# Extra TensorE filler matmuls inside each step of the delta-rule phase, written to an unused part of the PSUM banks for values and state

A Trainium2 kernel in raw Bass, reviewed for correctness before it was run.

## The reference

~~~python
import math
import jax, jax.numpy as jnp
from jax import lax
import numpy as np
D_MODEL = 1024
BATCH = 1
SEQ = 256
DEPTH = 1
DEC_BATCH = 1
DEC_SEQ = 1024
PAST_LEN = 128
A_HEADS = 8
A_HEAD_DIM = 64
A_WIDTH = A_HEADS * A_HEAD_DIM
A_CONV = 5
A_CHUNK = 64
B_GROUPS = ((128, 1), (512, 4), (2048, 16))
B_HEADS_PER_GROUP = 4
B_HEADS = B_HEADS_PER_GROUP * len(B_GROUPS)
B_HEAD_DIM = 64
B_WIDTH = B_HEADS * B_HEAD_DIM
B_OUT_WIDTH = B_HEADS_PER_GROUP * B_HEAD_DIM
B_BLOCK = 64
N_EXPERTS = 16
D_EXPERT = 1024
CAPACITY_FACTOR = 2
EPS = 1e-6
NEG = -1e30
SPLIT_POINTS = (3 * A_WIDTH,
                4 * A_WIDTH,
                4 * A_WIDTH + 2 * A_HEADS,
                4 * A_WIDTH + 4 * A_HEADS,
                4 * A_WIDTH + 4 * A_HEADS + 3 * B_WIDTH)
IN_WIDTH = 4 * A_WIDTH + 4 * A_HEADS + 3 * B_WIDTH + 2 * D_MODEL
kernel_name = "hybrid_deltanet_dilated_attn_ec_moe_encoder"
def rmsnorm(x, g):
    xf = x.astype(jnp.float32)
    y = xf * lax.rsqrt(jnp.mean(xf * xf, axis=-1, keepdims=True) + EPS)
    return (y * g.astype(jnp.float32)).astype(x.dtype)
def l2norm(x):
    xf = x.astype(jnp.float32)
    return xf * lax.rsqrt(jnp.sum(xf * xf, axis=-1, keepdims=True) + EPS)
def alibi_slopes():
    return jnp.asarray(2.0 ** (-8.0 * np.arange(1, B_HEADS + 1) / B_HEADS), dtype=jnp.float32)
def centred_depthwise_conv(x, w):
    c = x.shape[-1]
    pad = (A_CONV - 1) // 2
    return lax.conv_general_dilated(x, w.astype(x.dtype)[:, None, :], window_strides=(1,),
                                    padding=[(pad, pad)], dimension_numbers=('NWC', 'WIO', 'NWC'),
                                    feature_group_count=c)
def gated_delta_chunked(q, k, v, g, beta):
    bn, s, h, dk = q.shape
    dv = v.shape[-1]
    n = s // A_CHUNK
    f32 = jnp.float32
    def to_chunks(t):
        return t.astype(f32).reshape(bn, n, A_CHUNK, h, -1).transpose(1, 0, 3, 2, 4)
    qc = to_chunks(q) * (dk ** -0.5)
    kc, vc = to_chunks(k), to_chunks(v)
    gc = g.astype(f32).reshape(bn, n, A_CHUNK, h).transpose(1, 0, 3, 2)
    bc = beta.astype(f32).reshape(bn, n, A_CHUNK, h).transpose(1, 0, 3, 2)
    gcum = jnp.cumsum(gc, axis=-1)
    idx = jnp.arange(A_CHUNK)
    causal = idx[:, None] >= idx[None, :]
    strict = idx[:, None] > idx[None, :]
    decay = jnp.where(causal, jnp.exp(jnp.minimum(gcum[..., :, None] - gcum[..., None, :], 0.0)), 0.0)
    kb = kc * bc[..., None]
    lower = jnp.where(strict, jnp.einsum('nbhcd,nbhed->nbhce', kb, kc) * decay, 0.0)
    tmat = lower + jnp.eye(A_CHUNK, dtype=f32)
    rhs = jnp.concatenate([vc * bc[..., None], kb * jnp.exp(gcum)[..., None]], axis=-1)
    sol = lax.linalg.triangular_solve(tmat, rhs, left_side=True, lower=True, unit_diagonal=True)
    u, w = sol[..., :dv], sol[..., dv:]
    attn_intra = jnp.where(causal, jnp.einsum('nbhcd,nbhed->nbhce', qc, kc) * decay, 0.0)
    def step(state, inp):
        q_i, k_i, u_i, w_i, a_i, g_i = inp
        v_new = u_i - jnp.einsum('bhcd,bhdv->bhcv', w_i, state)
        o = (jnp.einsum('bhcd,bhdv->bhcv', q_i * jnp.exp(g_i)[..., None], state)
             + jnp.einsum('bhce,bhev->bhcv', a_i, v_new))
        g_last = g_i[..., -1]
        state = (state * jnp.exp(g_last)[..., None, None]
                 + jnp.einsum('bhcd,bhcv->bhdv', k_i * jnp.exp(g_last[..., None] - g_i)[..., None], v_new))
        return state, o
    state0 = jnp.zeros((bn, h, dk, dv), f32)
    _, o = lax.scan(step, state0, (qc, kc, u, w, attn_intra, gcum))
    return o.transpose(1, 0, 3, 2, 4).reshape(bn, s, h, dv)
def dilated_window_attention(q, k, v, window, dilation, slopes):
    bn, s, h, dh = q.shape
    side = window // (2 * dilation)
    length = s // dilation
    nb = -(-length // B_BLOCK)
    lp = nb * B_BLOCK
    bd = bn * dilation
    def to_phases(t):
        t = t.astype(jnp.float32).reshape(bn, length, dilation, h, dh).transpose(0, 2, 1, 3, 4)
        return jnp.pad(t.reshape(bd, length, h, dh), ((0, 0), (0, lp - length), (0, 0), (0, 0)))
    def neighbours(t):
        tb = jnp.pad(t, ((0, 0), (B_BLOCK, B_BLOCK), (0, 0), (0, 0))).reshape(bd, nb + 2, B_BLOCK, h, dh)
        return jnp.concatenate([tb[:, :-2], tb[:, 1:-1], tb[:, 2:]], axis=2)
    qb = to_phases(q).reshape(bd, nb, B_BLOCK, h, dh)
    kb = neighbours(to_phases(k))
    vb = neighbours(to_phases(v))
    qpos = jnp.arange(nb)[:, None] * B_BLOCK + jnp.arange(B_BLOCK)[None, :]
    kpos = (jnp.arange(nb)[:, None] - 1) * B_BLOCK + jnp.arange(3 * B_BLOCK)[None, :]
    delta = kpos[:, None, :] - qpos[:, :, None]
    valid = (jnp.abs(delta) <= side) & (kpos[:, None, :] >= 0) & (kpos[:, None, :] < length)
    dist = (jnp.abs(delta) * dilation).astype(jnp.float32)
    scores = (jnp.einsum('bnqhd,bnkhd->bhnqk', qb, kb) * (dh ** -0.5)
              - slopes[:, None, None, None] * dist)
    scores = jnp.where(valid, scores, NEG)
    lse = jax.nn.logsumexp(scores, axis=-1)
    p = jnp.exp(scores - lse[..., None])
    o = jnp.einsum('bhnqk,bnkhd->bnqhd', p, vb).reshape(bd, lp, h, dh)[:, :length]
    lse = lse.transpose(0, 2, 3, 1).reshape(bd, lp, h)[:, :length]
    o = o.reshape(bn, dilation, length, h, dh).transpose(0, 2, 1, 3, 4).reshape(bn, s, h, dh)
    lse = lse.reshape(bn, dilation, length, h).transpose(0, 2, 1, 3).reshape(bn, s, h)
    return o, lse
def token_mixer(hn, w_in, conv_w, a_log, dt_bias, a_norm, w_proj_a, w_proj_b, w_out):
    bn, s, _ = hn.shape
    dt = hn.dtype
    proj = jnp.einsum('bsd,dc->bsc', hn, w_in)
    qkv_a, z, beta_raw, alpha_raw, qkv_b, gates = jnp.split(proj, SPLIT_POINTS, axis=-1)
    qkv_a = jax.nn.silu(centred_depthwise_conv(qkv_a, conv_w))
    qa, ka, va = [t.reshape(bn, s, A_HEADS, A_HEAD_DIM) for t in jnp.split(qkv_a, 3, axis=-1)]
    qa, ka = l2norm(qa), l2norm(ka)
    beta = jax.nn.sigmoid(beta_raw.astype(jnp.float32)).reshape(bn, s, 2, A_HEADS)
    g = (-jnp.exp(a_log.astype(jnp.float32))
         * jax.nn.softplus(alpha_raw.astype(jnp.float32).reshape(bn, s, 2, A_HEADS) + dt_bias.astype(jnp.float32)))
    o_fwd = gated_delta_chunked(qa, ka, va, g[:, :, 0], beta[:, :, 0])
    flip = lambda t: jnp.flip(t, axis=1)
    o_bwd = flip(gated_delta_chunked(flip(qa), flip(ka), flip(va), flip(g[:, :, 1]), flip(beta[:, :, 1])))
    oa = rmsnorm(o_fwd + o_bwd, a_norm) * jax.nn.silu(z.astype(jnp.float32).reshape(bn, s, A_HEADS, A_HEAD_DIM))
    ya = jnp.einsum('bsc,cd->bsd', oa.reshape(bn, s, A_WIDTH).astype(dt), w_proj_a)
    qb, kb, vb = [t.reshape(bn, s, B_HEADS, B_HEAD_DIM) for t in jnp.split(qkv_b, 3, axis=-1)]
    slopes = alibi_slopes()
    outs, lses = [], []
    for gi, (window, dilation) in enumerate(B_GROUPS):
        hs = slice(gi * B_HEADS_PER_GROUP, (gi + 1) * B_HEADS_PER_GROUP)
        o_g, lse_g = dilated_window_attention(qb[:, :, hs], kb[:, :, hs], vb[:, :, hs], window, dilation, slopes[hs])
        outs.append(o_g)
        lses.append(lse_g)
    weights = jax.nn.softmax(jnp.stack(lses, axis=0), axis=0)
    ob = jnp.sum(weights[..., None] * jnp.stack(outs, axis=0), axis=0)
    yb = jnp.einsum('bsc,cd->bsd', ob.reshape(bn, s, B_OUT_WIDTH).astype(dt), w_proj_b)
    gate_a, gate_b = jnp.split(jax.nn.sigmoid(gates), 2, axis=-1)
    return jnp.einsum('bsd,de->bse', gate_a * ya + gate_b * yb, w_out)
def expert_choice_ffn(hn, w_router, w_gate, w_up, w_down):
    bn, s, d = hn.shape
    t = bn * s
    cap = (CAPACITY_FACTOR * t) // N_EXPERTS
    xt = hn.reshape(t, d)
    aff = jax.nn.softmax(jnp.einsum('td,de->te', xt, w_router).astype(jnp.float32), axis=-1)
    gate, idx = lax.top_k(aff.T, cap)
    xe = xt[idx]
    hdn = jax.nn.silu(jnp.einsum('ecd,edf->ecf', xe, w_gate)) * jnp.einsum('ecd,edf->ecf', xe, w_up)
    ye = jnp.einsum('ecf,efd->ecd', hdn, w_down) * gate[..., None].astype(hn.dtype)
    y = jnp.zeros_like(xt).at[idx.reshape(-1)].add(ye.reshape(-1, d))
    return y.reshape(bn, s, d)
def run_trunk(x, norm_mix, w_in, conv_w, a_log, dt_bias, a_norm, w_proj_a, w_proj_b, w_out,
              norm_ffn, w_router, w_gate, w_up, w_down, norm_final):
    for l in range(DEPTH):
        x = x + token_mixer(rmsnorm(x, norm_mix[l]), w_in[l], conv_w[l], a_log[l], dt_bias[l], a_norm[l],
                            w_proj_a[l], w_proj_b[l], w_out[l])
        x = x + expert_choice_ffn(rmsnorm(x, norm_ffn[l]), w_router[l], w_gate[l], w_up[l], w_down[l])
    return rmsnorm(x, norm_final)
def setup_inputs(seed: int = 0) -> dict:
    key = jax.random.key(seed)
    ks = jax.random.split(key, 20)
    f32 = jnp.float32
    nrm = lambda k, shape, scale: jax.random.normal(k, shape, f32) * scale
    dt0 = jnp.exp(jax.random.uniform(ks[6], (DEPTH, 2, A_HEADS), f32, math.log(1e-3), math.log(1e-1)))
    return {
        "x_prompt": nrm(ks[0], (BATCH, SEQ, D_MODEL), 1.0),
        "x_sample": nrm(ks[1], (DEC_BATCH, DEC_SEQ, D_MODEL), 1.0),
        "norm_mix": 1.0 + nrm(ks[2], (DEPTH, D_MODEL), 0.02),
        "w_in": nrm(ks[3], (DEPTH, D_MODEL, IN_WIDTH), D_MODEL ** -0.5),
        "conv_w": nrm(ks[4], (DEPTH, A_CONV, 3 * A_WIDTH), A_CONV ** -0.5),
        "a_log": jnp.log(jax.random.uniform(ks[5], (DEPTH, 2, A_HEADS), f32, 1.0, 16.0)),
        "dt_bias": dt0 + jnp.log(-jnp.expm1(-dt0)),
        "a_norm": 1.0 + nrm(ks[7], (DEPTH, A_HEAD_DIM), 0.02),
        "w_proj_a": nrm(ks[8], (DEPTH, A_WIDTH, D_MODEL), A_WIDTH ** -0.5),
        "w_proj_b": nrm(ks[9], (DEPTH, B_OUT_WIDTH, D_MODEL), B_OUT_WIDTH ** -0.5),
        "w_out": nrm(ks[10], (DEPTH, D_MODEL, D_MODEL), D_MODEL ** -0.5),
        "norm_ffn": 1.0 + nrm(ks[11], (DEPTH, D_MODEL), 0.02),
        "w_router": nrm(ks[12], (DEPTH, D_MODEL, N_EXPERTS), D_MODEL ** -0.5),
        "w_gate": nrm(ks[13], (DEPTH, N_EXPERTS, D_MODEL, D_EXPERT), D_MODEL ** -0.5),
        "w_up": nrm(ks[14], (DEPTH, N_EXPERTS, D_MODEL, D_EXPERT), D_MODEL ** -0.5),
        "w_down": nrm(ks[15], (DEPTH, N_EXPERTS, D_EXPERT, D_MODEL), D_EXPERT ** -0.5),
        "norm_final": 1.0 + nrm(ks[16], (D_MODEL,), 0.02),
    }
def reference(x_prompt, x_sample, norm_mix, w_in, conv_w, a_log, dt_bias, a_norm, w_proj_a, w_proj_b,
              w_out, norm_ffn, w_router, w_gate, w_up, w_down, norm_final):
    y_prompt = run_trunk(x_prompt, norm_mix, w_in, conv_w, a_log, dt_bias, a_norm, w_proj_a, w_proj_b, w_out,
                         norm_ffn, w_router, w_gate, w_up, w_down, norm_final)
    y_sample = run_trunk(x_sample, norm_mix, w_in, conv_w, a_log, dt_bias, a_norm, w_proj_a, w_proj_b, w_out,
                         norm_ffn, w_router, w_gate, w_up, w_down, norm_final)
    return (y_prompt, y_sample)
_drawn_inputs = setup_inputs
def setup_inputs(seed=0):
    import zlib
    import numpy as np
    out = dict(_drawn_inputs(seed))
    spreads = {}
    factors = {'norm_mix': 2.969, 'a_norm': 4.656, 'norm_ffn': 3.375, 'norm_final': 2.861}
    for name, (base, spread) in spreads.items():
        noise = np.random.default_rng([zlib.crc32(name.encode()), seed]).standard_normal(out[name].shape)
        drawn = base * np.exp(spread * noise) if base else spread * noise
        out[name] = __import__('jax').numpy.asarray(drawn.astype(out[name].dtype))
    for name, factor in factors.items():
        out[name] = (out[name] * factor).astype(out[name].dtype)
    return out
~~~

## The kernel before

This version passed the check below.

Parts that the change does not touch are left out, as marked.

~~~python
from contextlib import ExitStack, contextmanager
from dataclasses import dataclass
import numpy as np
import concourse.bass as bass
from concourse import mybir
ALU = mybir.AluOpType
ACT = mybir.ActivationFunctionType
F32 = mybir.dt.float32
U32 = mybir.dt.uint32
AX = mybir.AxisListType
P = 128
D = 1024
KT = D // P
TS, TP = 1024, 256
T = TS + TP
NT = T // P
CHUNKS = ((0, 512), (512, 512), (1024, 256))
CONV = 5
RAW = T + 6
EPS = 1e-6
A_TILES = 12
TOK_COLS = 3360
TOK_BLOCK = 336
TOK_BLOCKS = TOK_COLS // TOK_BLOCK
@contextmanager
def signals(nc):
    held = []
    def signal(name):
        held.append(nc.alloc_semaphore(name))
# ... lines 30 to 33 left out
HEADS, HD = 8, 64
CH = 64
STEPS = T // CH
S_STEPS = TS // CH
# ... lines 38 to 63 left out
LN_AND_EXP = "natural_log_exp_and_others"
CHUNK_TILES = 4
def channel_weights(nc, ctx):
    sb = lambda n, d: ctx.enter_context(nc.sbuf_tensor(n, [P, 2, KT, P], d))
    sem = nc.alloc_semaphore
    return ChannelWeights(sb("ch_w", F32), sb("ch_w_rounded", F32R), sb("ch_w_rest", F32R), [sem(f"ch_w_ready{b}") for b in range(2)], sem("ch_w_rounded"), sem("ch_w_split"),
                          ctx.enter_context(nc.psum_tensor("ch_wide", [P, 2, 2, 512], F32)), sem("ch_proj_done"))
# ... lines 71 to 74 left out
def phase_norm(nc, io, nT, nT_lo, ident, weights, spare):
    with ExitStack() as ctx:
        sb = lambda n, s, d=F32: ctx.enter_context(nc.sbuf_tensor(n, s, d))
        ps = lambda n, s: ctx.enter_context(nc.psum_tensor(n, s, F32))
        sem = ctx.enter_context(signals(nc))
        SPARE_TILES = 3
# ... lines 81 to 89 left out
        GROUPED = [(0,), (1,), *((t, t + 1) for t in range(2, NT, 2))]
# ... lines 91 to 103 left out
        with nc.Block() as block:
# ... lines 105 to 187 left out
            def _(pe):
# ... lines 189 to 194 left out
                AHEAD = 3
# ... lines 196 to 212 left out
CH_TILES = 24
GAP = T + 2
PAD = 64
QK_COLS = PAD + TS + PAD + TP + PAD
GROUPS = (1, 4, 16)
def phase_channels(nc, io, dr, nT, nT_lo, ident, weights, tokens):
    with ExitStack() as ctx:
        sb = lambda n, s, d=F32: ctx.enter_context(nc.sbuf_tensor(n, s, d))
        ps = lambda n, s: ctx.enter_context(nc.psum_tensor(n, s, F32))
# ... lines 222 to 255 left out
        KN_STORES = 4
        def region(b, j):
            return wide[:, b, j, :] if j < 2 else tail[:, 0:CHUNKS[2][1]]
        with nc.Block() as block:
# ... lines 260 to 312 left out
            def _(pe):
# ... lines 314 to 359 left out
                pe.wait_ge(tok_done, 3 * A_TILES)
                keep_busy(pe, aux[:, 0, 0:P], ident, 12)
            @block.scalar
            def _(act):
# ... lines 364 to 479 left out
GH = 4
WIN = 2 * P
OUT_W = GH * HD + 2 * GH
V_ROWS = QK_COLS
UNIT_HEADS = [2 * (s % 2) + s // 2 for s in range(GH)]
LOADED_AHEAD = 3
PAIRS_AHEAD = 2
UNITS = 3 * NT
MIXER_AT = (4, 5, 6)
BEGUN_AT = (7, 8)
ORDER = (*range(TS // P, NT), *range(TS // P))
V_RING = 5
V_BLOCKS = NT + 2
# ... lines 493 to 495 left out
def bias_of(t, g):
    if t >= TS // P:
        return (0 if t == TS // P else 2, 6, 7)[g]
    return ((0 if t == 0 else 2 if t == TS // P - 1 else 1), 3 + t % 2, 5)[g]
def keep_busy(pe, bank, ident, count):
    for _ in range(count):
        pe.matmul(bank, ident[:], ident[:], start=True, stop=True)
def phase_attention(nc, io, dr, ident, spare, begun, load_mixer_first):
    with ExitStack() as ctx:
        sb = lambda n, s, d=F32: ctx.enter_context(nc.sbuf_tensor(n, s, d))
        ps = lambda n, s: ctx.enter_context(nc.psum_tensor(n, s, F32))
# ... lines 507 to 553 left out
        FIRST_TABLES = [bias_of(ORDER[0], g) for g in range(3)]
        OTHER_TABLES = []
# ... lines 556 to 559 left out
        with nc.Block() as block:
# ... lines 561 to 630 left out
            def _(pe):
# ... lines 632 to 651 left out
                def weigh(u):
# ... lines 653 to 667 left out
                    mm.then_inc(weighed, 1)
                keep_busy(pe, values[:, 0, 0:P], ident, 12)
                for u in range(UNITS + 3):
                    if u < UNITS:
                        score(u)
                    if u < 2:
                        keep_busy(pe, values[:, 0, 0:P], ident, 8)
                    if 0 <= u - 3:
                        weigh(u - 3)
                    if 0 <= u - 2 < UNITS:
                        turn(u - 2)
                keep_busy(pe, scores[:, 0, 0, 0, 0:P], ident, 24)
            @block.scalar
            def _(act):
# ... lines 682 to 742 left out
BIASES = 8
PICKED = ((0, 0), (1, 0), (TS // P - 1, 0), (0, 1), (1, 1), (0, 2), (TS // P, 1), (TS // P, 2))
SLOPES = [float(x) for x in (2.0 ** (-8.0 * np.arange(1, 13) / 12)).astype(np.float32)]
# ... lines 746 to 760 left out
BLK = 32
FAR = (slice(0, BLK), slice(P - BLK, P))
NEAR = (slice(BLK, 2 * BLK), slice(2 * BLK, 3 * BLK))
NH = HEADS
# ... lines 765 to 768 left out
BETA_AT, ALPHA_AT, V_AT, Z_AT, GATE_AT = 0, 16, 32, 800, 1312
COLS = 5 * HEADS
GROUP_COUNT = TOK_BLOCKS * NT
VALUES_BEFORE = 3
def step_at(s):
    return 21 + 15 * s // 4
class TokenWeights:
    def __init__(self, nc, ctx):
        sb = lambda n, s, d=F32: ctx.enter_context(nc.sbuf_tensor(n, s, d))
# ... lines 778 to 781 left out
        self.loaded = nc.alloc_semaphore("tk_w_ready")
        self.rounded_done = nc.alloc_semaphore("tk_w_first_rounded")
        self.split_done = nc.alloc_semaphore("tk_w_first_split")
        self.rows_stored = nc.alloc_semaphore("ch_rows_stored")
def phase_tokens(nc, io, dr, nT, nT_lo, ident, tokens):
    with ExitStack() as ctx:
        sb = lambda n, s, d=F32: ctx.enter_context(nc.sbuf_tensor(n, s, d))
        ps = lambda n, s: ctx.enter_context(nc.psum_tensor(n, s, F32))
        sem = ctx.enter_context(signals(nc))
        BANKS = 4
        PARTS = 4
# ... lines 793 to 802 left out
        DCOLS_AT = 4 * NT * 2 * HEADS
        PACKED_AT = DCOLS_AT + NT * 2 * COLS
        TRI_AT = PACKED_AT + NT * 32
# ... lines 806 to 859 left out
        LAQ_STORES = 5
        SLOTS_N = range(GROUP_COUNT + 4)
# ... lines 862 to 1201 left out
BATCH = 4
TOKEN_BATCHES = 3
BATCH_STRIDE = 5
LATE_GROUPS = STEPS // BATCH - TOKEN_BATCHES
BLOCK = BLK * BLK
TERMS = (BLK // 2) * (BLK // 2)
PART_ROWS = (0, 8, 15, 22, BLK - 1)
# ... lines 1209 to 1261 left out
RING = 4
# ... lines 1263 to 1270 left out
LOADED_EARLY = 2
LOADS = 10
DELTA_SHAPES = dict(at=[P, NH, CH], kq=[P, NH, 2 * CH], off=[P, NH, BLK], x0=[P, NH, BLK], x1=[P, NH, BLK], kv=[P, 2, NH, HD])
# ... lines 1274 to 1293 left out
class EarlyLoads:
# ... lines 1295 to 1304 left out
    CONSTANTS = 16 * 4
    def start(self, engine, io, dr, s):
        if s == 0:
            engine.dma_start(self.spread[:], io["spread"]).then_inc(self.const_in, 16)
            load_columns(engine, dr, self.cols, self.const_in)
        load_across(engine, dr, self.off[s], self.x0[s], self.loaded[s], s)
        load_inverse(engine, dr, self.x1[s], self.loaded[s], s)
        for d in range(2):
            load_tokens(engine, dr, self.kv[s], self.loaded[s], s, d)
        load_keys_queries(engine, dr, self.kq[s], self.loaded[s], s)
        load_attended(engine, dr, self.at[s], self.loaded[s], s)
def early_loads(nc, ctx):
    sb = lambda n, shape: ctx.enter_context(nc.sbuf_tensor(n, shape, F32))
    of = {n: [sb(f"dl_{n}{r}", shape) for r in range(LOADED_EARLY)] for n, shape in DELTA_SHAPES.items()}
    spread = sb("dl_spread", [P, CH])
    cols = sb("dl_cols", [P, STEPS, 5, NH])
    return EarlyLoads(**of, cols=cols, spread=spread, const_in=nc.alloc_semaphore("dl_const_in"), loaded=[nc.alloc_semaphore(f"dl_loaded{b}") for b in range(LOADED_EARLY)])
AHEAD_STEPS = RING - 1
MIXER_STEPS = (4, 7, 10, 13)
FIRST_TILE_STEP = STEPS - 3
def phase_delta(nc, io, dr, ident, begun, load_mixer, first_tile):
    with ExitStack() as ctx:
        sb = lambda n, s, d=F32: ctx.enter_context(nc.sbuf_tensor(n, s, d))
        ps = lambda n, s: ctx.enter_context(nc.psum_tensor(n, s, F32))
        sem = ctx.enter_context(signals(nc))
        ring = lambda name, early: [*early, *(sb(f"dl_{name}{r}", DELTA_SHAPES[name]) for r in range(LOADED_EARLY, RING))]
        at, kq, off, x0, x1, kv = (ring(n, e) for n, e in zip(DELTA_SHAPES, (begun.at, begun.kq, begun.off, begun.x0, begun.x1, begun.kv)))
        cols = begun.cols
        col = lambda s, k: (cols[:, s, k, :] if isinstance(s, int) else cols[:, bass.ds(s, 1), k, :].rearrange("p s h -> p (s h)"))
        xt = sb("dl_xt", [P, RING, NH, CH])
        rhs = sb("dl_rhs", [P, RING, NH, HD])
        kd = sb("dl_kd", [P, RING, NH, HD])
        prod = sb("dl_prod", [P, NH, BLK])
        r = sb("dl_r", [P, NH, HD])
        vb = sb("dl_v", [P, NH, HD])
        state = sb("dl_state", [P, NH, HD])
        kept = sb("dl_kept", [P, NH, HD])
        ostage = sb("dl_ostage", [P, 2, NH, HD])
        spread = begun.spread
        ybank = ps("dl_ybank", [P, 2, 2, NH, BLK])
        uobank = ps("dl_uobank", [P, 2, 2, NH, HD])
        vsbank = ps("dl_vsbank", [P, 2, 2, 4, HD])
        vbank, sbank = vsbank[:, :, 0], vsbank[:, :, 1]
        const_in = begun.const_in
        loaded = [*begun.loaded, *(sem(f"dl_loaded{b}") for b in range(LOADED_EARLY, RING))]
        stored = [sem(f"dl_stored{b}") for b in range(2)]
        xt_ready, rhs_ready, prepared = sem("dl_xt_ready"), sem("dl_rhs_ready"), sem("dl_prepared")
        lx_done, corrected, kq_done, v_done, kd_done, at_done = (sem(f"dl_{n}_done") for n in ("lx", "corrected", "kq", "v", "kd", "at"))
        prod_out, xt_out, r_out, kept_out, v_out, o_out = (sem(f"dl_{n}_out") for n in ("prod", "xt", "r", "kept", "v", "o"))
        state_out, cleared = sem("dl_state_out"), sem("dl_state_cleared")
        pe_turns = sem("dl_pe_turns")
        paired = lambda t: t.rearrange("p (a h) c -> p a h c", a=2)
        with nc.Block() as block:
            @block.sync
            def _(sp):
                def tokens(s, d):
                    if s >= RING:
                        sp.wait_ge(prepared, s - RING + 1)
                    load_tokens(sp, dr, kv[s % RING], loaded[s % RING], s, d)
                for s in range(LOADED_EARLY, AHEAD_STEPS):
                    load_across(sp, dr, off[s], x0[s], loaded[s], s)
                    load_inverse(sp, dr, x1[s], loaded[s], s)
                    for d in range(2):
                        tokens(s, d)
                    load_keys_queries(sp, dr, kq[s], loaded[s], s)
                    load_attended(sp, dr, at[s], loaded[s], s)
                for p in range(STEPS):
                    s = p + AHEAD_STEPS
                    if s < STEPS:
                        b = s % RING
                        sp.wait_ge(kq_done, p + 1)
                        sp.wait_ge(lx_done, p + 1)
                        load_across(sp, dr, off[b], x0[b], loaded[b], s)
                        sp.wait_ge(lx_done, p + 2)
                        tokens(s, 0)
                        sp.wait_ge(v_done, p + 1)
                        tokens(s, 1)
                        sp.wait_ge(corrected, p + 2)
                        load_keys_queries(sp, dr, kq[b], loaded[b], s)
                        sp.wait_ge(kd_done, p + 1)
                        if p >= 1:
                            sp.wait_ge(at_done, p)
                        load_attended(sp, dr, at[b], loaded[b], s)
                    if p in MIXER_STEPS:
                        sp.wait_ge(at_done, p + 1)
                        load_mixer(sp, MIXER_STEPS.index(p))
                    if p == FIRST_TILE_STEP:
                        for b in range(2):
                            sp.wait_ge(stored[b], 32 * S_STEPS // 2)
                        first_tile.load(sp, io, dr)
                for b in range(2):
                    sp.wait_ge(stored[b], 32 * STEPS // 2)
            @block.gpsimd
            def _(pool):
                pool.memset(state[:], 0.0).then_inc(cleared, 1)
                pool.wait_ge(const_in, EarlyLoads.CONSTANTS)
                def prepare(s, b, i, prompt):
                    pool.wait_ge(loaded[b], 16 * LOADS * (i + 1))
                    if not early(s, RING):
                        pool.wait_ge(kd_done, s - RING + 1)
                    pool.tensor_tensor(xt[:, b].rearrange("p h (k c) -> p h k c", c=BLK), x1[b][:].unsqueeze(2).to_broadcast([P, NH, CH // BLK, BLK]),
                                       spread[:].rearrange("p (k c) -> p k c", c=BLK).unsqueeze(1).to_broadcast([P, NH, CH // BLK, BLK]), ALU.mult).then_inc(xt_ready, 1)
                    pool.tensor_tensor(rhs[:, b], kv[b][:, 1], bc_head(col(s, 0)), ALU.mult).then_inc(rhs_ready, 1)
                    pool.tensor_tensor(kd[:, b], kv[b][:, 0], bc_head(col(s, 2)), ALU.mult).then_inc(prepared, 1)
                for s in range(RING):
                    prepare(s, s, 0, False)
                with pool.Fori(1, S_STEPS // RING) as i:
                    for b in range(RING):
                        prepare(RING * i + b, b, i, False)
                prepare(S_STEPS, 0, S_STEPS // RING, True)
                pool.wait_ge(state_out, S_STEPS)
                pool.memset(state[:], 0.0).then_inc(cleared, 1)
                for s in range(S_STEPS + 1, STEPS):
                    prepare(s, s % RING, s // RING, True)
                first_tile.sums(pool)
                first_tile.scale(pool)
            @block.tensor
            def _(pe):
                halves = (slice(0, HD), slice(HD, P))
                def passed(s):
                    if not isinstance(s, int):
                        pe.sem_inc(pe_turns, 1)
                def product(bank, lhs, moving, done):
                    for wave in range(2):
                        for n in range(4):
                            for d, rows in enumerate(halves):
                                h = 4 * ((wave + d) % 2) + n
                                mm = pe.matmul(bank[rows, h // 4, n, :], lhs[rows, h, :], moving[rows, h, :], start=True, stop=True)
                    mm.then_inc(done, 1)
                def from_state(s, b):
                    if isinstance(s, int):
                        pe.wait_ge(cleared, 1 if s < S_STEPS else 2)
                    if not early(s, 1):
                        pe.wait_ge(state_out, s)
                    if not early(s, 2):
                        pe.wait_ge(o_out, 2 * s - 2)
                    passed(s)
                    for h in range(NH):
                        for d, rows in enumerate(halves):
                            mm = pe.matmul(uobank[:, b % 2, d, h, :], kq[b][rows, h, :], state[rows, h, :], start=(h == 0), stop=False, skip_group_check=True)
                    mm.then_inc(kq_done, 1)
                def across(s, b, i):
                    pe.wait_ge(loaded[b], 16 * LOADS * (i + 1))
                    if not early(s, 1):
                        pe.wait_ge(prod_out, 2 * s)
                    passed(s)
                    for h in range(NH):
                        for d in range(2):
                            mm = pe.matmul(ybank[NEAR[d], d, 0, h, :], off[b][FAR[d], h, :], x0[b][FAR[d], h, :], start=True, stop=True)
                    mm.then_inc(lx_done, 1)
                def solve(s, b):
                    pe.wait_ge(xt_out, 2 * s + 2)
                    pe.wait_ge(r_out, 2 * s + 2)
                    if not early(s, 1):
                        pe.wait_ge(v_out, s)
                    passed(s)
                    product(vbank, xt[:, b], r, v_done)
                def correction(s, b):
                    pe.wait_ge(prod_out, 2 * s + 2)
                    if not early(s, 1):
                        pe.wait_ge(xt_out, 2 * s)
                    passed(s)
                    for h in range(NH):
                        for d in range(2):
                            mm = pe.matmul(ybank[FAR[d], d, 1, h, :], prod[NEAR[d], h, :], x1[b][NEAR[d], h, :], start=True, stop=True)
                    mm.then_inc(corrected, 1)
                def to_state(s, b):
                    pe.wait_ge(v_out, s + 1)
                    pe.wait_ge(prepared, s + 1)
                    if not early(s, 1):
                        pe.wait_ge(state_out, s)
                    passed(s)
                    product(sbank, kd[:, b], vb, kd_done)
                def to_output(s, b):
                    pe.wait_ge(v_out, s + 1)
                    passed(s)
                    for h in range(NH):
                        for d, rows in enumerate(halves):
                            mm = pe.matmul(uobank[halves[1 - d], b % 2, d, h, :], at[b][rows, h, :], vb[rows, h, :], start=False, stop=True, skip_group_check=True)
                    mm.then_inc(at_done, 1)
                def step(s, b, i, prompt):
                    more = not (isinstance(s, int) and s == STEPS - 1)
                    nb, ni = (b + 1) % RING, i + (b + 1) // RING
                    from_state(s, b)
                    if more:
                        across(s + 1, nb, ni)
                    solve(s, b)
                    if more:
                        correction(s + 1, nb)
                        to_state(s, b)
                    to_output(s, b)
                idle_bank = uobank[:, 1, 0].rearrange("p h c -> p (h c)")[:, 0:P]
                keep_busy(pe, idle_bank, ident, 4)
                across(0, 0, 0)
                keep_busy(pe, idle_bank, ident, 2)
                correction(0, 0)
                keep_busy(pe, idle_bank, ident, 2)
                ring_steps(pe, step)
                keep_busy(pe, ybank[:, 0].rearrange("p w h c -> p (w h c)")[:, 0:P], ident, 16)
            @block.scalar
            def _(act):
                def step(s, b, i, prompt):
                    act.wait_ge(v_done, s + 1)
                    act.copy(paired(vb[:]), vbank).then_inc(v_out, 1)
                    if isinstance(s, int) and s == STEPS - 2:
                        first_tile.activate(act)
                    act.wait_ge(at_done, s + 1)
                    if not early(s, 2):
                        act.wait_ge(stored[b % 2], 32 * (2 * i + b // 2))
                    for d in range(2):
                        half = slice(HD * (1 - d), HD * (1 - d) + HD)
                        act.copy(ostage[half, b % 2], uobank[half, b % 2, d]).then_inc(o_out, 1)
                    act.wait_ge(o_out, 2 * s + 2)
                    if not (isinstance(s, int) and s + AHEAD_STEPS >= STEPS):
                        nb = (b + AHEAD_STEPS) % RING
                        if not early(s, 1):
                            act.wait_ge(xt_ready, s)
                            act.wait_ge(corrected, s)
                        load_inverse(act, dr, x1[nb], loaded[nb], s + AHEAD_STEPS)
                    for d, chunk in enumerate(places(s, prompt)):
                        act.dma_start(dr["o_delta"][d, bass.ds(chunk * CH, CH), :], ostage[HD * (1 - d):HD * (1 - d) + HD, b % 2].rearrange("p h c -> p (h c)")).then_inc(stored[b % 2], 16)
                    if isinstance(s, int) and s == STEPS - 2:
                        first_tile.roots(act)
                ring_steps(act, step)
            @block.vector
            def _(dve):
                dve.wait_ge(const_in, EarlyLoads.CONSTANTS)
                def masked(s, b):
                    dve.wait_ge(lx_done, s + 1)
                    if not early(s, 1):
                        dve.wait_ge(corrected, s)
                    for d in range(2):
                        dve.tensor_copy(prod[NEAR[d]], ybank[NEAR[d], d, 0]).then_inc(prod_out, 1)
                def transposed(s, b):
                    dve.wait_ge(corrected, s + 1)
                    dve.wait_ge(xt_ready, s + 1)
                    for d in range(2):
                        dve.tensor_copy(xt[FAR[d], b, :, BLK * (1 - d):BLK * (1 - d) + BLK], ybank[FAR[d], d, 1]).then_inc(xt_out, 1)
                def remainder(s, b):
                    dve.wait_ge(kq_done, s + 1)
                    dve.wait_ge(rhs_ready, s + 1)
                    for d in range(2):
                        half = slice(HD * d, HD * d + HD)
                        dve.tensor_tensor(r[half], rhs[half, b], uobank[half, b % 2, d], ALU.subtract).then_inc(r_out, 1)
                def keep(s, b):
                    if isinstance(s, int):
                        dve.wait_ge(cleared, 1 if s < S_STEPS else 2)
                    if not early(s, 1):
                        dve.wait_ge(state_out, s)
                    dve.tensor_tensor(kept[:], state[:], bc_head(col(s, 3)), ALU.mult).then_inc(kept_out, 1)
                def carried(s, b):
                    dve.wait_ge(kd_done, s + 1)
                    dve.wait_ge(kept_out, s + 1)
                    dve.tensor_tensor(paired(state[:]), sbank, paired(kept[:]), ALU.add).then_inc(state_out, 1)
                def step(s, b, i, prompt):
                    more = not (isinstance(s, int) and s == STEPS - 1)
                    nb = (b + 1) % RING
                    remainder(s, b)
                    if not more:
                        first_tile.weighted(dve)
                        return
                    masked(s + 1, nb)
                    keep(s, b)
                    transposed(s + 1, nb)
                    carried(s, b)
                    if isinstance(s, int) and s == STEPS - 2:
                        first_tile.statistics(dve)
                masked(0, 0)
                transposed(0, 0)
                ring_steps(dve, step)
def delta_constants():
    i = np.arange(P)
    d, r, c = (i[:, None] // CH), i[:, None] % CH, np.arange(CH)[None]
    causal = np.where(np.where(d == 0, c >= r, c <= r), 0.0, -1e30)
    f = lambda a: np.ascontiguousarray(a, np.float32)
    return dict(causal=f(causal), spread=f(r // BLK == c // BLK))
EXPERTS = 16
CAP_S, CAP_P = 2 * TS // EXPERTS, 2 * TP // EXPERTS
SLOTS = CAP_S + CAP_P
HALF = 512
MIXER_WEIGHTS = len(MIXER_AT) + len(MIXER_STEPS)
def next_place(nc):
    return -(-nc.sbuf_base // 32) * 32
def shared_weights(nc, ctx, io):
    held_at = next_place(nc)
    held = ctx.enter_context(nc.sbuf_tensor("weights", [P, HELD, KT, PIECE], F32))
    wide = [held[:, n:n + 2].rearrange("p s k c -> p (s k c)").rearrange("p (k c) -> p k c", c=D) for n in range(0, HELD, 2)]
    mixer = wide[0], wide[1][:, 0:2], wide[2:]
    mixer_ready = nc.alloc_semaphore("mixer_weights_ready")
    mixer_rest_ready = nc.alloc_semaphore("mixer_rest_ready")
    w_loaded = [nc.alloc_semaphore(f"expert_weights_{n}_loaded") for n in range(HELD)]
    rows = lambda w: w.rearrange("(k p) c -> p k c", p=P)
    def load_mixer_first(engine, n):
        dst, src = ((mixer[0][:, 0:2], rows(io["w_proj_a"])[:, 0:2]), (mixer[0][:, 2:4], rows(io["w_proj_a"])[:, 2:4]), (mixer[1], rows(io["w_proj_b"])))[n]
        engine.dma_start(dst, src).then_inc(mixer_ready, 16)
    def load_mixer(engine, k):
        engine.dma_start(mixer[2][0][:, k], rows(io["w_out"])[:, k]).then_inc(mixer_ready, 16)
    def load_mixer_rest(engine):
        engine.dma_start(mixer[2][1], io["w_out"].rearrange("(k p) c -> p k c", p=P)[:, 4:]).then_inc(mixer_rest_ready, 16)
    def load_expert(engine, pieces):
        for n in pieces:
            engine.dma_start(held[:, n], io["w_expert"][0, n]).then_inc(w_loaded[n], 16)
    return mixer, mixer_ready, load_mixer_first, load_mixer, mixer_rest_ready, load_mixer_rest, held, held_at, w_loaded, load_expert
GANG = 4
GANGS = EXPERTS // GANG
QUARTERS = P // CAP_P
QUARTER = D // QUARTERS
class FirstTile:
    def __init__(self, nc, ctx, held):
        sb = lambda n, s: ctx.enter_context(nc.sbuf_tensor(n, s, F32))
        room = held[:, 6:8].rearrange("p s k c -> p (s k c)")
        width = HEADS * HD
        self.gates = held[:, 3].rearrange("p k c -> p (k c)")
        self.od = room[:, 0:2 * width].rearrange("p (d c) -> p d c", d=2)
        self.z = room[:, 2 * width:3 * width]
        self.sq = room[:, 3 * width:4 * width]
        self.att = room[:, 4 * width:4 * width + 3 * OUT_W].rearrange("p (g c) -> p g c", g=3)
        self.wv = room[:, 6 * width:6 * width + 3 * GH * HD].rearrange("p (g c) -> p g c", g=3)
        self.on = sb("ft_on", [P, width])
        self.ob = sb("ft_ob", [P, GH * HD])
        self.st = sb("ft_st", [P, 128])
        self.again = sb("ft_again", [P, HD])
        self.eps = sb("ft_eps", [P, 1])
        names = ("loaded", "eps", "sum", "sq", "mean", "dm", "silu", "ln", "rstd", "exp", "gated", "on", "weighted")
        self.loaded, self.eps_set, self.summed, self.squared, self.mean, self.dm, self.silu, self.ln, self.rstd, self.exp, self.gate_done, self.on_done, self.weighted_done = (
            nc.alloc_semaphore(f"ft_{n}") for n in names)
    LOADS = 6
    def load(self, sp, io, dr):
        rows = slice(0, P)
        for d in range(2):
            sp.dma_start(self.od[:, d], dr["o_delta"][d, rows, :]).then_inc(self.loaded, 16)
        sp.dma_start(self.z, dr["proj_tok"][rows, Z_AT:Z_AT + HEADS * HD]).then_inc(self.loaded, 16)
        sp.dma_start(self.att.rearrange("p g c -> p (g c)"), dr["att_out"][rows, :]).then_inc(self.loaded, 16)
        sp.dma_start(self.gates, dr["proj_tok"][rows, GATE_AT:GATE_AT + 2 * D]).then_inc(self.loaded, 16)
        sp.dma_start(self.again[:], io["a_norm"].partition_broadcast(P)).then_inc(self.loaded, 16)
    def sums(self, pool):
        pool.memset(self.eps[:], EPS).then_inc(self.eps_set, 1)
        pool.wait_ge(self.loaded, 16 * self.LOADS)
        pool.tensor_tensor(self.on[:], self.od[:, 0], self.od[:, 1], ALU.add).then_inc(self.summed, 1)
        pool.wait_ge(self.summed, 1)
        pool.tensor_tensor(self.sq, self.on[:], self.on[:], ALU.mult).then_inc(self.squared, 1)
    def scale(self, pool):
        heads = self.on[:].rearrange("p (h c) -> p h c", h=HEADS)
        pool.wait_ge(self.rstd, 1)
        pool.tensor_tensor(heads, heads, bc_head(self.st[:, 0:HEADS]), ALU.mult).then_inc(self.on_done, 1)
        pool.wait_ge(self.on_done, 1)
        pool.tensor_tensor(heads, heads, self.again[:].unsqueeze(1).to_broadcast([P, HEADS, HD]), ALU.mult).then_inc(self.on_done, 1)
        pool.wait_ge(self.on_done, 2)
        pool.wait_ge(self.silu, 1)
        pool.tensor_tensor(self.on[:], self.on[:], self.z, ALU.mult).then_inc(self.on_done, 1)
    def activate(self, act):
        act.wait_ge(self.loaded, 16 * self.LOADS)
        act.activation(self.z, self.z, ACT.Silu).then_inc(self.silu, 1)
    def roots(self, act):
        act.preload_act_table_set(LN_AND_EXP)
        act.wait_ge(self.mean, 1)
        act.wait_ge(self.eps_set, 1)
        act.activation(self.st[:, 8:16], self.st[:, 8:16], ACT.Ln, bias=self.eps[:], scale=1.0 / HD).then_inc(self.ln, 1)
        act.wait_ge(self.ln, 1)
        act.activation(self.st[:, 0:8], self.st[:, 8:16], ACT.Exp, scale=-0.5).then_inc(self.rstd, 1)
        act.wait_ge(self.dm, 3)
        act.activation(self.st[:, 16:28], self.st[:, 16:28], ACT.Exp).then_inc(self.exp, 1)
    def open_gates(self, act):
        act.activation(self.gates, self.gates, ACT.Sigmoid).then_inc(self.gate_done, 1)
    def statistics(self, dve):
        st, m = self.st, self.att[:, :, GH * HD:GH * HD + GH]
        dve.wait_ge(self.loaded, 16 * self.LOADS)
        dve.tensor_tensor(st[:, 28:32], m[:, 0, :], m[:, 1, :], ALU.min).then_inc(self.dm, 1)
        dve.wait_ge(self.dm, 1)
        dve.tensor_tensor(st[:, 28:32], st[:, 28:32], m[:, 2, :], ALU.min).then_inc(self.dm, 1)
        dve.wait_ge(self.dm, 2)
        dve.tensor_tensor(st[:, 16:28].rearrange("p (g h) -> p g h", g=3), st[:, 28:32].unsqueeze(1).to_broadcast([P, 3, GH]), m, ALU.subtract).then_inc(self.dm, 1)
        dve.wait_ge(self.squared, 1)
        dve.tensor_reduce(st[:, 8:16], self.sq.rearrange("p (h c) -> p h c", h=HEADS), AX.X, ALU.add).then_inc(self.mean, 1)
    def weighted(self, dve):
        st, done = self.st, self.weighted_done
        e = st[:, 16:28].rearrange("p (g h) -> p g h", g=3)
        ed = st[:, 32:44].rearrange("p (g h) -> p g h", g=3)
# ... lines 1683 to 1696 left out
LAST = 5
ROUNDS = CAP_S // 8
PROMPT_ROUNDS = CAP_P // 8
LOW_TILES = 5
LOW_W, HIGH_W = LOW_TILES * P, TS - LOW_TILES * P
ROWS_H, ROWS_P = slice(0, EXPERTS), slice(32, 32 + EXPERTS)
LOW_AT_ONCE = {9: (0, 0, 1, 2), 10: (1, 1, 2, 3)}
LAST_SAMPLE = TS // P - 1
class Routing:
    def __init__(self, nc, ctx):
        sb = lambda n, s, d=F32: ctx.enter_context(nc.sbuf_tensor(n, s, d))
# ... lines 1708 to 1712 left out
def phase_merge(nc, io, dr, ident, weights, weights_ready, rest_ready, load_rest, load_ahead, first_tile, routing, held_at):
    with ExitStack() as ctx:
        sb = lambda n, s, d=F32: ctx.enter_context(nc.sbuf_tensor(n, s, d))
        ps = lambda n, s: ctx.enter_context(nc.psum_tensor(n, s, F32))
# ... lines 1717 to 1769 left out
        S = {n: sem(f"mg_{n}") for n in (
# ... lines 1771 to 1780 left out
        with nc.Block() as block:
# ... lines 1782 to 1873 left out
            def _(pe):
# ... lines 1875 to 1963 left out
                def wait_busy(count):
                    keep_busy(pe, y[:, 1, 0:P], ident, count)
                pe.sem_inc(S["out_done"], 2)
                turn_in(0)
# ... lines 1968 to 2339 left out
MERGE_STEPS = 6
POOL_SPLITS = {2: (0, 1), 3: (2, 3), 4: (4, 5)}
DVE_SPLITS = (6, 7)
BY_POOL = NT - 3
BUSY_NORMED, BUSY_COPY, BUSY_TURNED, BUSY_RANKS, BUSY_GATHER, BUSY_ROUNDED = 16, 4, 4, 16, 12, 8
DE = 1024
FT = DE // P
PIECE = 2 * P
NP = 3 * KT // 2
WIDE = 1024
HALVES = 2
HALF_TILES = FT // HALVES
HELD = 8
SPLIT = 5
AHEAD = 3
PLACES = 10
LAST_E = EXPERTS - 1
FINAL_SLOTS = NT // 2
FINAL_FIRST = 2
def phase_experts(nc, io, dr, ident, held, w_loaded, routing, y):
    with ExitStack() as ctx:
        sb = lambda n, s, d=F32: ctx.enter_context(nc.sbuf_tensor(n, s, d))
        ps = lambda n, s: ctx.enter_context(nc.psum_tensor(n, s, F32))
# ... lines 2363 to 2414 left out
        H = NT // FINAL_SLOTS
        def opens(e):
            return e % GANG == GANG - 1 and e + 1 < EXPERTS
        with nc.Block() as block:
# ... lines 2419 to 2475 left out
            def _(pe):
# ... lines 2477 to 2547 left out
                def turn_hidden_prompt(e, f):
                    pe.wait_ge(h_p, 2 * e + f + 1)
                    pe.transpose(turned_to(f)[:, 512:512 + P], hp[:], ident[:]).then_inc(hp_turned, 1)
                keep_busy(pe, s_acc[:, 1, 0, 0:P], ident, BUSY_GATHER)
                turn_in(0)
                keep_busy(pe, s_acc[:, 1, 0, 0:P], ident, BUSY_ROUNDED)
                for e in range(EXPERTS):
                    for n in range(NP):
# ... lines 2556 to 2748 left out
def layer(nc, io, y):
    dram = lambda n, s, d=F32: nc.dram_tensor(n, s, d, kind="Internal").ap()
# ... lines 2751 to 2758 left out
    with nc.sbuf_tensor("identity", [P, P], F32) as ident:
        with nc.sbuf_tensor("normed", [P, KT, T], F32R) as normed, nc.sbuf_tensor("normed_rest", [P, KT, T], F32R) as normed_lo:
# ... lines 2761 to 2810 left out
def kernel(**inputs):
# ... lines 2812 to 2815 left out
    io = {n[3:]: nc.dram_tensor(n, a.shape, mybir.dt.from_np(a.dtype), kind="ExternalInput").ap() for n, a in arrays.items()}
    y = nc.dram_tensor("y", [T, D], F32, kind="ExternalOutput").ap()
# ... lines 2818 to 2821 left out
~~~

## The change

The change keeps TensorE active while a step of the delta recurrence waits on VectorE and ScalarE, so that its clock does not fall back to half rate. Every step except the last issues three identity matmuls before `solve` and one more before `to_state`. Their results go to `idle_states`, 128 columns of the state-update half of `vsbank`, which is free between one step's `carried` and the next `to_state` and is fully overwritten before it is read again.

~~~diff
--- before.py
+++ after.py
@@ -1487,14 +1487,17 @@
                     nb, ni = (b + 1) % RING, i + (b + 1) // RING
                     from_state(s, b)
                     if more:
                         across(s + 1, nb, ni)
+                        keep_busy(pe, idle_states, ident, 3)
                     solve(s, b)
                     if more:
                         correction(s + 1, nb)
+                        keep_busy(pe, idle_states, ident, 1)
                         to_state(s, b)
                     to_output(s, b)
                 idle_bank = uobank[:, 1, 0].rearrange("p h c -> p (h c)")[:, 0:P]
+                idle_states = vsbank[:, 0, 1, 0:2].rearrange("p n c -> p (n c)")
                 keep_busy(pe, idle_bank, ident, 4)
                 across(0, 0, 0)
                 keep_busy(pe, idle_bank, ident, 2)
                 correction(0, 0)
~~~

## The check

The check is the build for the chip, then a run in the instruction-level simulator with its race detector on. The run must end, and the outputs must be finite and agree with the reference within bounds. The ways it can end:

A. it passes
B. a data race: two accesses to the same memory (SBUF, PSUM or DRAM) that nothing orders, a PSUM bank conflict among them
C. a semaphore race: a wait that different increments can meet, or an increment or clear that is not ordered with a wait and can change what the wait sees
D. deadlock or hang: instructions wait on each other for ever, whether the build finds the cycle, the simulator stops, or the run times out
E. NaN or inf turns up in an output or on the way
F. wrong values: finite, but they differ from the reference by more than the check allows
G. a read of memory that was never written or still holds another tile's data, or an access out of bounds
H. the build refuses the kernel: no space, an operand or instruction that the hardware rules do not allow, or a check of the builder such as low-precision accumulation
I. the chip stops the program with an error

## The review, before the run

**What the filler touches.** `vsbank` is `[P, 2, 2, 4, HD]` in float32, which is 4096 bytes per partition, or two PSUM banks. The outermost free index picks the bank. Bank 0 holds value heads 0–3 (`vbank[:, 0]`, bytes 0–1023) and state heads 0–3 (`sbank[:, 0]`, bytes 1024–2047). `idle_states = vsbank[:, 0, 1, 0:2]` is bytes 1024–1535 of bank 0. With `ident` as both operands, each filler writes all 128 partitions, so all four quadrants. It has no wait and no increment. `ybank` (2 banks), `uobank` (4) and `vsbank` (2) fill all eight banks, so no idle bank was available.

**Three fillers before `solve(s)`.**
- The last reader of these bytes is `carried(s-1)` on VectorE. `from_state(s)` has already executed `pe.wait_ge(state_out, s)`, so that read is closed.
- The other reader of bank 0 is ScalarE's `act.copy(paired(vb[:]), vbank)` of step s-1. `to_state(s-1)` and `to_output(s-1)` both waited for `v_out >= s`, so that is closed too.
- At s = 0 neither read has happened. At the sample-to-prompt change the `state_out` wait still holds. Safe.

**One filler before `to_state(s)`.** The bytes are free here, but the bank is not.
- `solve(s)` writes `vbank` in both banks and raises `v_done` to s+1.
- ScalarE then runs `act.wait_ge(v_done, s + 1)` and copies all of `vbank`, bank 0 included, over all partitions. It raises `v_out` to s+1 on completion.
- TensorE goes on to `correction(s+1)`, which waits for `prod_out >= 2s+4` and `xt_out >= 2s+2`. Both come from VectorE. `masked(s+1)` depends on `lx_done` and `corrected`, and neither depends on `v_out`.
- The filler follows at once. The wait that would order it, `pe.wait_ge(v_out, s + 1)`, is the first line of `to_state`, one statement later.

Taking s = 0: `v_done` is 1, ScalarE is copying, and TensorE needs only `prod_out >= 4` before the filler writes bank 0. No semaphore path runs from the copy's completion to that write. The Trainium skill's PSUM page says a TensorE write and a ScalarE access to one bank and quadrant collide even on disjoint columns. The sixteen matmuls of `correction` may often outlast the copy, but that is timing and not an order.

The older code kept this rule. `to_state` writes the same bank only after `v_out`, `solve` only after `state_out` and the previous `v_out`, and `uobank` alternates banks by step.

**Other checks.**
- Written bits: `start=True` clears bits in bank 0 but no data. Every `product` matmul is a single `start=True, stop=True`, so no sum is open there. The open sums between `from_state` and `to_output` lie in `uobank`.
- Values: `product(sbank, ...)` rewrites all rows and heads before `carried` reads, and the filler columns do not overlap `vbank`. Results stay correct if no collision occurs.
- Semaphore counts are unchanged. The fillers neither wait nor signal, so no deadlock or semaphore race is added.
- Build: `rearrange("p n c -> p (n c)")` joins contiguous dimensions into `[P, 128]` inside one bank. `idle_states` is bound before `ring_steps(pe, step)` calls `step`.
- Reads: `ident` is already used by fillers earlier in this phase. Nothing unwritten is read.
- The last step skips both fillers through `more`. The write-after-write between filler and product is on one in-order engine.

**Least trust:** `keep_busy(pe, idle_states, ident, 1)` between `correction(s + 1, nb)` and `to_state(s, b)`. The remaining doubt is whether the detector judges PSUM by bank or only by bytes.

A 0.15, B 0.80, C 0.01, D 0.01, E 0.005, F 0.01, G 0.005, H 0.005, I 0.005.

Forecast: B

## The result

The version failed with a data race.

~~~text
PsumBankConflict: PSUM bank conflict (core 0): PE WRITE(dl_vsbank) and the earlier Activation READ(dl_vsbank) both use PSUM bank 6, partitions 0-31, and nothing orders them: the earlier instruction is Activation instruction #593 and engine PE is only synchronized with Activation instructions through #592. Two engines may not access one 2048-byte PSUM bank within the same 32-partition quadrant at the same time, reads included and whether or not their bytes overlap (here partitions 0-127 on Activation and 0-127 on PE): the bank is one single-ported RAM per partition and the hardware does not arbitrate. On trn2 the NEFF runs to completion and NRT reports TRAINIUM_NC_ERROR_TYPE_PSUM_COLLISION (NRT_EXEC_COMPLETED_WITH_ERR, code 1004), a colliding read can return corrupted data and a colliding Activation or DVE write is mostly dropped; measured for every pairing of a PE write, an Activation read or write and a DVE read or write in one block, clean across quadrants and across banks. Order the two with a semaphore wait, or put them on different banks. (neuron-cc's scheduler fences such pairs, in a pass concourse does not run; Tile serializes the accesses to each PSUM bank.)
Prior Instruction I-11092 : ACT TensorCopy wait:S[dl_v_done]>=1 out=[dt.float32@dl_v_set:[[512, 128], [1, 512]]] in=[dt.float32@dl_vsbank_set:[[1024, 128], [512, 2], [1, 256]]]  update:S[dl_v_out]++1
Current Instruction I-9770 :  PE Matmult out=[dt.float32@dl_vsbank_set+256:[[1024, 128], [1, 128]]] in=[dt.float32@identity_set:[[128, 128], [1, 128]], dt.float32@identity_set:[[128, 128], [1, 128]]] start_tensor_calc=True stop_tensor_calc=True tile_size=(128, 128) tile_position=(0, 0) 
~~~

## The repair

A later version passed the same check. Against the failing version:

~~~diff
--- before.py
+++ after.py
@@ -1486,19 +1486,18 @@
                     more = not (isinstance(s, int) and s == STEPS - 1)
                     nb, ni = (b + 1) % RING, i + (b + 1) // RING
                     from_state(s, b)
                     if more:
                         across(s + 1, nb, ni)
                         keep_busy(pe, idle_states, ident, 3)
                     solve(s, b)
                     if more:
                         correction(s + 1, nb)
-                        keep_busy(pe, idle_states, ident, 1)
                         to_state(s, b)
                     to_output(s, b)
                 idle_bank = uobank[:, 1, 0].rearrange("p h c -> p (h c)")[:, 0:P]
                 idle_states = vsbank[:, 0, 1, 0:2].rearrange("p n c -> p (n c)")
                 keep_busy(pe, idle_bank, ident, 4)
                 across(0, 0, 0)
                 keep_busy(pe, idle_bank, ident, 2)
                 correction(0, 0)
                 keep_busy(pe, idle_bank, ident, 2)
~~~

## Why

**The fault.** The line that causes it is the single filler between correction and state update:

`keep_busy(pe, idle_states, ident, 1)`

It writes `idle_states = vsbank[:, 0, 1, 0:2]`. `vsbank` holds 1024 float32 elements per partition: two banks of 512. In each bank the first 256 elements are values and the next 256 are state. The filler starts at element 256, which matches `dl_vsbank_set+256` in the message, and runs to element 383, inside the first bank.

The value half of that same bank is what ScalarE reads in `act.copy(paired(vb[:]), vbank)`. The tool prints that read as `[[1024, 128], [512, 2], [1, 256]]`: elements 0–255 and 512–767. No byte is shared, but elements 0–255 and 256–383 lie in one 2048-byte bank, and both instructions use all 128 partitions.

**Order of events.** The copy waits for `S[dl_v_done]>=1`. Since `act.wait_ge(v_done, s + 1)` gives 1 only at s = 0, this is step 0.

1. `solve(0, b)` writes `vbank` and raises `v_done` to 1. ScalarE may now read the bank.
2. `correction(1, nb)` waits for `prod_out` at 4. That comes from `masked(1)` on VectorE, whose waits lead back to TensorE's own products and not to `v_out`.
3. The filler follows with no wait and writes the bank.
4. Only then does `to_state(0, b)` execute `pe.wait_ge(v_out, s + 1)`, the first wait that covers the copy.

The reported write must be this filler. The three fillers of step 0 are issued before `solve(0)`, so before the copy may start. Those of step 1 come after the `v_out` wait in `to_state(0)`. The tool's "only synchronized with Activation instructions through #592" says the same: the copy, #593, is the first ScalarE instruction TensorE has not been ordered after. Later steps with `more` true issue the same sequence; the tool reports only this pair.

**The repair.** It deletes that one filler line and nothing else. Between `solve` and the `v_out` wait TensorE then writes only `ybank`, through `correction`, so no TensorE write meets the copy in this bank. This cures the fault by removing the access; it does not merely hide it from the checker.

The three fillers before `solve` stay and are shown to pass. They write the same columns, but by then `from_state` has waited for `state_out`, and `to_state` of the previous step has waited for `v_out`. The definition of `idle_states` is therefore not at fault.

Another repair would keep the filler and place it inside `to_state`, after `pe.wait_ge(v_out, s + 1)` and before `product(sbank, kd[:, b], vb, kd_done)`, whose results it would otherwise overwrite. Not run.

**Not settled.** The report rests on missing order. It does not show how far the two accesses overlapped in time, or whether they overlapped at all. Nothing shown measures whether either group of fillers speeds the phase up.

## On a chip

It can, where the filler overlaps the copy in time: the Trainium skill's PSUM page reports a TensorE write against a ScalarE read in one bank and quadrant, disjoint columns included, as a hardware collision that ends with status 1004 and can give the reader, here the copy into `vb`, wrong data. The tool message says the same. How often the two would meet on a chip is not shown.

## The review in hindsight

The review was right. The deciding step was to check the bank separately from the bytes: "The bytes are free here, but the bank is not." It then followed TensorE's waits from `solve` through `correction` and found that the first `v_out` wait stands one statement after the filler.

Its separate treatment of the two groups was also confirmed. It called the three fillers before `solve` safe on the strength of `state_out` and `v_out`, and the repaired version keeps them and passes.

Its remaining doubt, whether the detector judges by bank or by bytes, is answered by the message: "whether or not their bytes overlap". No real flaw stands out.

## What to carry to other kernels

When a dummy or filler matmul is added, treat its PSUM output as an access to the whole 2048-byte bank in every quadrant it writes, not to the columns it names. Find every other engine's read or write of that bank. For each one that comes before the filler, check that a semaphore path from its completion, direct or through other engines, or an all-engine barrier, precedes the filler in the TensorE stream; for each one that comes after, check that a semaphore path runs to it from the completion of the filler or of a later matmul, or that an all-engine barrier stands between the two. The same filler target can be safe at one place in a step and a race a few lines later, so check each insertion point by itself.
